# A change to a kernel

A Trainium2 kernel in raw Bass. Each change is traced through the code before it is run; then its result is given, and at the end why.

## The inputs

From the reference program:

~~~python
D_MODEL = 1024
BATCH = 1
SEQ = 1024
DEPTH = 1
HEAD_DIM = 64
A_HEADS = 8
B_HEADS = 8
IDX_HEADS = 8
IDX_DIM = 64
DILATED_PATTERNS = ((128, 1), (512, 4), (2048, 16))
TOPK_MAX = 256
D_A = A_HEADS * HEAD_DIM
D_B = B_HEADS * HEAD_DIM
D_FF = ((8 * D_MODEL + 767) // 768) * 256
ROPE_THETA = 10000.0
RMS_EPS = 1e-6
BLOCK = 128
ATTN_SCALE = HEAD_DIM ** -0.5
IDX_SCALE = (IDX_DIM ** -0.5) * (IDX_HEADS ** -0.5)
IN_SPLITS = (D_A, D_A, D_A, D_B, HEAD_DIM, HEAD_DIM, IDX_HEADS * IDX_DIM, IDX_DIM, IDX_HEADS, D_MODEL, D_MODEL)
IN_OFFSETS = tuple(int(o) for o in np.cumsum(IN_SPLITS)[:-1])
D_IN = int(sum(IN_SPLITS))
MLA_HEADS = 4
MLA_NOPE = 128
MLA_ROPE = 64
MLA_V = 128
Q_LORA = D_MODEL // 4
KV_LORA = D_MODEL // 8
MLA_QK = MLA_NOPE + MLA_ROPE
MLA_WIDTH = MLA_HEADS * MLA_V
DIFF_HEADS = 4
DIFF_D = 64
DIFF_V = 2 * DIFF_D
DIFF_QK_WIDTH = DIFF_HEADS * 2 * DIFF_D
DIFF_WIDTH = DIFF_HEADS * DIFF_V
MIX_WIDTH = MLA_WIDTH + DIFF_WIDTH
D_FF_2 = 4 * D_MODEL
def setup_inputs(seed=0):
    out = dict(first_inputs(seed))
    for name, value in second_inputs(seed + 1).items():
        if name != "x":
            out[name + "_2"] = value
    return out
def setup_inputs(seed=0):
    import zlib
    import numpy as np
    out = dict(_drawn_inputs(seed))
    spreads = {}
    factors = {'norm_mix': 4.861,
     'norm_ffn': 2.951,
     'attn_norm_w_2': 2.816,
     'q_a_norm_w_2': 8.0,
     'kv_a_norm_w_2': 8.0,
     'mla_q_norm_w_2': 8.0,
     'mla_k_norm_w_2': 8.0,
     'diff_q_norm_w_2': 5.674,
     'diff_k_norm_w_2': 6.226,
     'diff_out_norm_w_2': 41.178,
     'mlp_norm_w_2': 9.195}
    for name, (base, spread) in spreads.items():
        noise = np.random.default_rng([zlib.crc32(name.encode()), seed]).standard_normal(out[name].shape)
        drawn = base * np.exp(spread * noise) if base else spread * noise
        out[name] = __import__('jax').numpy.asarray(drawn.astype(out[name].dtype))
    for name, factor in factors.items():
        out[name] = (out[name] * factor).astype(out[name].dtype)
    return out
~~~

## The kernel

This version passes the check below. Parts that the changes do not touch are left out, as marked.

~~~python
from contextlib import ExitStack
import math
import numpy as np
import concourse.bass as bass
from concourse import mybir
F32 = mybir.dt.float32
F32R = mybir.dt.float32r
I32 = mybir.dt.int32
ACT = mybir.ActivationFunctionType
ALU = mybir.AluOpType
AX = mybir.AxisListType
P = 128
T = 1024
D = 1024
QT = T // P
DC = D // P
HALF = 512
CH = P * DC
HD = 64
# ... lines 20 to 23 left out
ATTN_SCALE = HD ** -0.5
# ... lines 25 to 59 left out
    def mark(self, *key, by=1):
        self.count += by
        self.known[key] = self.count
        return self.sem, by
    def at(self, *key):
        return self.sem, self.known.get(key, 1) if self.known is not None else 1
# ... lines 66 to 75 left out
def _emit(nc, ctx, known, a):
    base0 = (nc.sbuf_base + 63) // 64 * 64
    def at(name, offset, shape, dt=F32):
        return nc.alloc_sbuf_tensor_at(name, shape, dt, offset=base0 + offset)
    K = 1024
    G1, G2, WB, M0, X0, R0 = 0, 64 * K, 128 * K, 152 * K, 152 * K + 7424, 184 * K + 7424
    g1h, g1l = at("g1_hi", G1, [P, DC, T], F32R), at("g1_lo", G1 + 32 * K, [P, DC, T], F32R)
    g2h, g2l = at("g2_hi", G2, [P, DC, T], F32R), at("g2_lo", G2 + 32 * K, [P, DC, T], F32R)
    w_raw = [at(f"w_raw{s}", WB + 4 * K * s, [P, CH]) for s in range(2)]
    w_hi = [at(f"w_hi{s}", WB + 8 * K + 4 * K * s, [P, CH], F32R) for s in range(2)]
# ... lines 86 to 92 stand in the diff
    eps_c = at("eps_c", M0 + 6400, [P, 1])
    lam_v = at("lam_v", M0 + 6464, [HD, 8])
    lam_e = at("lam_e", M0 + 6528, [P, 4])
    mn, mnp = at("mn", M0 + 6592, [P, 8]), at("mn_part", M0 + 6624, [P, 8])
    sm = at("sm", M0 + 6656, [P, 8])
    rc = at("rc", M0 + 6720, [P, 8])
    wiT = at("wiT", M0 + 6848, [P, QT, 8])
    tab = at("tab", M0 + 7104, [HD, 4])
    edge, above = at("edge", M0 + 7168, [P, QT]), at("above", M0 + 7200, [P, QT])
    flip, spare = at("flip", M0 + 7232, [P, QT], I32), at("spare", M0 + 7264, [P, QT])
    xres = at("x_res", X0, [P, DC, T])
    ya = at("y_a", X0, [P, 4, T])
    yb = at("y_b", X0 + 16 * K, [P, 4, T])
    cosr, sinr = at("cos_r", R0, [P, T]), at("sin_r", R0 + 4 * K, [P, T])
    rot1, rot2 = at("rot1", R0 + 8 * K, [P, T]), at("rot2", R0 + 12 * K, [P, T])
    qab = [at(f"qa{s}", G2 + 4 * K * s, [P, T]) for s in range(2)]
    kab = [at(f"ka{s}", G2 + 8 * K + 4 * K * s, [P, T]) for s in range(2)]
# ... lines 110 to 132 left out
    tabf, tabh = at("tab_full", M0 + 7296, [HD, 8]), at("tab_hi", M0 + 7328, [HD, 8], F32R)
# ... lines 134 to 154 left out
    mpt = [at(f"mpt{s}", G1 + o * K, [P, HALF]) for s, o in enumerate((12, 14, 44))]
    cqf = [at(f"cqf{s}", X0 + o * K, [P, T]) for s, o in enumerate((12, 20, 24))]
    sqc = [at(f"sq_c{s}", o, [P, T]) for s, o in enumerate((X0 + 16 * K, R0, G2))]
    clh = [at(f"cl_hi{s}", o * K, [P, T], F32R) for s, o in enumerate((32, 92, 100))]
    cll = [at(f"cl_lo{s}", o * K, [P, T], F32R) for s, o in enumerate((40, 96, 104))]
    rkv = at("r_kv", G1 + 48 * K, [P, T])
    cos2, sin2, turned = at("cos_2", G2 + 44 * K, [P, T]), at("sin_2", G2 + 48 * K, [P, T]), at("cos_part", G2 + 60 * K, [P, T])
    swapped = [at(f"sin_part{s}", G2 + o * K, [P, T]) for s, o in enumerate((24, 8))]
    krz, uqz = at("kr_z", G2 + 52 * K, [P, T]), [at(f"uq_z{p}", G2 + (16 + 4 * p) * K, [P, T]) for p in range(2)]
    krb = at("kr_b", X0 + 28 * K, [P, T])
    mqr = [at(f"mqr{p}", X0 + o * K, [P, T]) for p, o in enumerate((20, 24))]
    def by_head(name, first, later, dt=F32):
        bufs = [at(f"{name}_{n}", o, [P, T], dt) for n, o in enumerate((first, later))]
        return [bufs[h > 0] for h in range(4)]
    sqn, mrt = by_head("sqn", G2 + 44 * K, G1 + 52 * K), by_head("mrt", G2 + 48 * K, G1 + 8 * K)
# ... lines 170 to 175 stand in the diff
        return [bufs[n] for n in (0, 1, 0, 2)]
    HI_Q, LO_Q, HI_K, LO_K = (64, 16, 100), (68, 20, 92), (72, 24, 104), (76, 28, 96)
# ... lines 178 to 180 left out
    rq, rk, rkl, rkz = ([at(f"{name}{s}", G2 + (28 * s + o) * K, [P, T], dt) for s in range(2)] for name, o, dt in (
        ("q_rope_hl", 16, F32R), ("k_rope_hh", 20, F32R), ("k_rope_lo", 24, F32R), ("k_rope", 24, F32)))
    mvb = [at(f"mv{s}", G2 + 56 * K + 4 * K * s, [P, QT, P]) for s in range(2)]
# ... lines 184 to 186 left out
    B_AT = {B11: G2, T1: G2 + 8 * K, B21: G2 + 16 * K, T2: G2 + 24 * K, B22: G1, T4: G1 + 8 * K, T3: G1 + 16 * K}
# ... lines 188 to 190 left out
    crow = [at(f"c{r}", G1 + (24 + 4 * r) * K, [P, T]) for r in range(2)]
# ... lines 192 to 210 left out
    def sig(name):
        return Signal(ctx.enter_context(nc.semaphore(name)), known.setdefault(name, {}))
    w_in_dma = [sig(f"w_loaded{s}") for s in range(2)]
    s_whi, s_wlo = sig("w_hi_done"), sig("w_lo_done")
    s_big = sig("big_done")
    s_rel = sig("big_released")
    s_arel = sig("big_read_act")
# ... lines 218 to 246 left out
    s_gt, s_sg = sig("gate_scaled"), sig("gate_done")
    s_mg, s_mgh, s_mgl = sig("merged"), sig("merged_hi"), sig("merged_lo")
# ... lines 249 to 254 stand in the diff
    s_ur = [[sig(f"up_weights_loaded{s}{t}") for t in range(2)] for s in range(2)]
    s_as, s_ah, s_al = sig("weight_sum"), sig("weight_block_hi"), sig("weight_block_lo")
# ... lines 257 to 343 left out
        stage = "lin" if name == "va0" else "rope"
# ... lines 345 to 405 left out
    def attend(units, filler, late, before=None):
# ... lines 407 to 468 left out
    filler, late = {}, {}
# ... lines 470 to 475 left out
    late[3], late[5] = [("lamp",)], [("lam",)]
# ... lines 477 to 485 left out
    for tiles, after in zip(batches[1:], ranks[1:]):
# ... lines 487 to 514 left out
    add("ss", "final")
    add("ss", "attn2")
# ... lines 517 to 526 left out
    add("dv0")
    add("dnorm", "dk", 0)
    add("v_t", "dv0")
# ... lines 530 to 535 stand in the diff
            27: [("uqr",)],
            28: [("mh", 0), ("mn0", "k", 0)],
            29: [("ksum", 0), ("v_t", "mv0"), ("mn0", "q", 0)],
# ... lines 539 to 542 left out
    carry = attend_pairs([(s, ti) for h in range(4) for s in d_steps[h] for ti in range(2)], filler, early, late)
# ... lines 544 to 549 left out
    early, late = {}, {}
    late[2] = [("dsq", "do", 2)]
    early[4] = [("donorm", 2)]
    late[4] = [("dsq", "do", 3)]
    early[6] = [("donorm", 3)]
    for h in range(3):
        u = 8 * h
        late[u] = [("mh", h + 1)]
        late[u + 1] = [("v_t", f"mv{h + 1}"), ("mn0", "q", h + 1)]
        early[u + 3] = [("mn1", "q", h + 1), ("mn2", "q", h + 1)]
# ... lines 560 to 565 stand in the diff
    carry = attend_pairs([(s, ti) for h in range(4) for s in m_steps[h] for ti in range(2)], {}, early, late)
    last_product(carry)
    add("y2split", 3)
    for j in range(DC):
        add("out2", j)
    add("ss", "mlp2")
# ... lines 572 to 577 left out
    for n in reversed([n for n, x in enumerate(S) if x[0] == "donorm" or (x[0] == "dnorm" and x[2])]):
        S.insert(apply_at(n, *S[n]), ("apply", *S[n]))
    def chunk_of(stage, x):
        if stage in ("rope", "lin"):
            return x[0]
        if stage in ("kiwi", "kbvb", "uqr"):
# ... lines 584 to 588 left out
        if stage in ("up", "mh", "out"):
# ... lines 590 to 595 left out
        elif stage in ("mlp1", "mlp2"):
# ... lines 597 to 688 left out
    def nb_of(key):
        return nb["f"] if key == "attn2" else nb["x" if key == "mix" else "r"]
# ... lines 691 to 697 left out
    def out_norm(h):
        return (sqy, rty) if h < 2 else (sqo, rto)
    def ss_of(key):
        return nb_of(key)["ss"]
# ... lines 702 to 728 left out
    def _(pe):
# ... lines 730 to 760 left out
        def passes(out, m, slot, terms, first=0, last=None):
            total = 3 * len(terms)
            for p in range(first, total if last is None else last):
                col, hi, lo, ready = terms[p // 3]
                if ready is not None and p % 3 == 0:
                    pe.wait_ge(*ready)
# ... lines 767 to 771 left out
        def weight_job(name, key, m, terms, by=s_rel, end=True):
# ... lines 773 to 783 left out
        def chunk_terms(xh, xl, n=DC, k0=0, ready=None, col=0):
            return [(col + P * k, xh[:, k0 + k, :], xl[:, k0 + k, :], ready(k) if ready else None) for k in range(n)]
        def full_product(key, by, terms, ready=None):
            out = take(key, by)
            for n, (w, x) in enumerate(terms):
                if ready is not None and n == len(terms) - 1:
                    pe.wait_ge(*ready)
                for h in range(2):
                    ins = pe.matmul(out[:, HALF * h:HALF * h + HALF], w, x[:, HALF * h:HALF * h + HALF],
                                    start=n == 0, stop=n == len(terms) - 1)
# ... lines 794 to 800 stand in the diff
            for b in range(QT // per_bank):
                if tn[0] >= 2:
                    pe.wait_ge(s_te.sem, tn[0] - 1)
# ... lines 804 to 810 left out
        pe.wait_ge(*s_mm.at("ones"))
# ... lines 812 to 817 left out
        for stage, *x in S:
            if stage == "biasrow":
                pe.wait_ge(*s_dv.at("onehot"))
                pe.wait_ge(*s_mm.at("tabr"))
                for q in range(2):
                    out = take(("br", q), s_arel)
                    for b in range(2):
                        ins = pe.matmul(out[0:8, HALF * b:HALF * b + HALF], tabr[:, :],
                                        ohr[:, T * q + HALF * b:T * q + HALF * b + HALF], start=True, stop=True)
                    ins.then_inc(*s_big.mark("br", q))
# ... lines 828 to 834 stand in the diff
                if j >= 3:
                    pe.wait_ge(*s_nl.at("mix", j - 3))
                if j % 3 == 2:
# ... lines 838 to 841 left out
            elif stage == "ss":
# ... lines 843 to 845 left out
                        sum_of_squares(key)
                    continue
                if key in ("q_a", "kv_a"):
# ... lines 849 to 858 stand in the diff
                gh, gl = (g1h, g1l) if norm == "mix" else (g2h, g2l)
                first = name in ("qi0", "dv0")
                weight_job(name, (name,), P, chunk_terms(gh, gl, ready=(lambda k: s_nl.at(norm, k)) if first else None),
                           by=s_arel if stage == "rope" else s_rel)
            elif stage == "ahead":
                weave(x[0])
            elif stage == "begin":
                name = weights_at(stage, x)
                gh, gl = (g2h, g2l) if x[0] == "krope" or (x[0] == "lin" and name[0] in "dc") else (g1h, g1l)
                job.update(name=name, key=(name,), m=P, terms=chunk_terms(gh, gl), done=0, bank=None,
                           by=s_rel if gh is g2h or name[:2] == "va" else s_arel)
            elif stage in ("kiwi", "kbvb"):
                weight_job(stage, (stage,), HD + 8 if stage == "kiwi" else P, chunk_terms(g1h, g1l), by=s_arel)
# ... lines 872 to 877 left out
            elif stage == "v_t":
                name, = x
                src = vf if name[0] == "v" else (dvf if name[0] == "d" else mvf[int(name[2])])
                ready = s_rel.at("mh", int(name[2]), "v") if name[0] == "m" else s_rel.at(name)
                if name == "dv0":
                    ready = s_hn.at("dv0")
# ... lines 884 to 1008 left out
            elif stage in BLOCKED:
# ... lines 1010 to 1032 left out
                for q in range(7):
                    pe.wait_ge(*s_blo.at(out_stage, q))
                    if q == 4:
                        pe.wait_ge(*s_arel.at("ss", key))
# ... lines 1037 to 1051 left out
                for gi, (f0, fn) in enumerate(groups1 if one else groups2):
# ... lines 1053 to 1056 left out
                    if gi == 3 and not one:
                        s_big.count = b1
                        for j in range(DC):
                            pe.wait_ge(s_wlo.sem, w1 + j + 1)
                            pe.wait_ge(*(s_rel.at(stage, j - 2) if j >= 2 else s_rel.at(stage, "part", gi - 1, DC - 2 + j)))
                            ready = (lambda k: s_xlo.at(stage, f0 + k)) if j == 0 else None
                            passes(big[(p0 + j) % 2], P, (w1 + j) % 2, chunk_terms(gh, gl, fn, ready=ready)).then_inc(*s_big.mark(stage, j))
# ... lines 1064 to 1068 left out
                    with pe.Fori(0, DC // 2, 1) as i:
                        for u in range(2):
# ... lines 1071 to 1074 left out
                            ready = (lambda k: s_xlo.at(stage, f0 + k)) if u == 0 else (lambda k: None)
                            passes(big[(p0 + u) % 2], P, (w1 + u) % 2, chunk_terms(gh, gl, fn, ready=ready)).then_inc(s_big.sem, 1)
# ... lines 1077 to 1087 left out
            elif stage in ("mlp1", "mlp2"):
# ... lines 1089 to 1094 left out
                for gi, (f0, fn) in enumerate(groups):
# ... lines 1096 to 1112 left out
                    with pe.Fori(0, n_down // 2, 1) as i:
                        for u in range(2):
                            pe.wait_ge(s_wlo.sem, i * 2 + (w1 + u + 1))
                            pe.wait_ge(s_rel.sem, i * 2 + (r1 + u - 1))
                            ready = (lambda k: (s_mgl.sem, a1 + k + 1) if k >= fn - 2 else None) if u == 0 else (lambda k: None)
                            passes(big[(p0 + u) % 2], P, (w1 + u) % 2, chunk_terms(g1h, g1l, fn, ready=ready)).then_inc(s_big.sem, 1)
# ... lines 1119 to 1128 left out
            elif stage == "dnorm":
                which, h = x
                pe.wait_ge(*s_msq.at(which, h))
                sq, _ = head_norm(which, h)
                full_product(("dnorm", which, h), s_arel, [(blocks[:, :], sq[:, :])])
# ... lines 1134 to 1140 stand in the diff
                    weight_job("uqr", ("uqr", pr), P, terms(pr), end=pr == 1)
            elif stage == "mh":
                h, = x
                q = [(P * k, clh[k][:, :], cll[k][:, :], None) for k in range(2)]
                kv = lambda n: [(P * (2 + n), clh[2][:, :], cll[2][:, :], s_nl.at("c", 2))]
                weight_job(f"mh{h}", ("mh", h, "q"), P, q, end=False)
                weight_job(f"mh{h}", ("mh", h, "k"), P, kv(0), end=False)
# ... lines 1148 to 1155 stand in the diff
        pt_log = []
        def split(w):
# ... lines 1158 to 1163 left out
            act.activation(w_hi[w % 2][:, 0:n], w_raw[w % 2][:, 0:n], ACT.Copy).then_inc(*s_whi.mark(w))
        def norm(key, j, xj, ready, gain, dest, free=(), scale=1.0):
            act.wait_ge(*ready)
# ... lines 1167 to 1169 left out
            n = nb_of(key)
            last = key in ("ffn", "mlp2") and j == DC - 1
            for part in ("square", "hi") if last else ("hi", "square"):
                if part == "hi" and dest is not None:
                    act.activation(dest, xj, ACT.Copy, scale=gains[:, g:g + 1]).then_inc(*s_nh.mark(key, j))
                if part == "square":
                    if j >= 2:
                        act.wait_ge(*(s_ssd if key == "attn2" else s_ss).at(key, j - 2))
                    act.activation(n["sq"][j % 2][:, :], xj, ACT.Square, scale=scale).then_inc(*s_sq.mark(key, j))
        def weight_hi(stage, q, n):
# ... lines 1180 to 1187 left out
            act.activation(ah[q][:, :], az[q][:, :] if src is None else src, ACT.Copy).then_inc(*s_ah.mark(stage, q, n))
        def read_bank(key, dest, width, free=()):
# ... lines 1190 to 1195 left out
            act.activation(dest, src, ACT.Copy).then_inc(*s_te.mark(*key))
            tn[0] += 1
        def root(key, mean, dest, free=(), final=None):
# ... lines 1199 to 1205 left out
            act.activation(dest, big[pair[key]][:, :], ACT.Ln, scale=mean, bias=eps_c[:, :]).then_inc(*s_arel.mark(*key))
            act.wait_ge(*s_arel.at(*key))
# ... lines 1208 to 1211 left out
        def take_out(key, rows):
# ... lines 1213 to 1218 left out
            act.activation(zb[0:rows, :], big[pair[key]][0:rows, :], ACT.Copy).then_inc(*s_arel.mark(*key))
            swap_log.append(key)
        exps, scales = [], []
        def scale_next():
# ... lines 1223 to 1225 left out
            for lane, i, m in lanes(st, 0):
                p, c = st["prob"][0][n % 2][:, lane, 0:keys(st, i)], 4 * (n % 2) + 2 * lane
                act.activation(p, p, ACT.Copy, scale=rc[:, c:c + 1]).then_inc(*s_nrm.mark(s, lane))
        def exp_next():
            if exps:
                key, ready, p, c = exps.pop(0)
                act.wait_ge(*s_rel.at(*ready))
                act.activation(p, p, ACT.Exp, scale=-1.0, bias=mn[:, c:c + 1], accum_out=sm[:, c:c + 1]).then_inc(*s_ex.mark(*key))
        act.wait_ge(*s_mm.at("ones"))
        for stage, *x in S:
# ... lines 1236 to 1247 left out
            if stage == "gate":
# ... lines 1249 to 1255 left out
                act.activation(gst(j)[:, :], big[pair[(name,)]][:, :], ACT.Copy).then_inc(*s_arel.mark(name))
            if stage == "iparts":
# ... lines 1258 to 1261 left out
                for m in range(2):
                    r = slice(HD * m, HD * m + HD)
                    act.activation(qst[c % 2][m][r, :], qab[c % 2][r, :], ACT.Copy).then_inc(*s_ih.mark(c, m))
            elif stage == "kparts":
                act.wait_ge(*s_dup.at("kiwi"))
                act.activation(kih[:, :], kib[:, :], ACT.Copy).then_inc(*s_ih.mark("k"))
            elif stage == "biasrow":
                for q in range(2):
                    act.wait_ge(*s_big.at("br", q))
                    act.activation(brow[:, T * q:T * q + T], big[pair[("br", q)]][0:8, :], ACT.Copy).then_inc(*s_arel.mark("br", q))
            elif stage == "lam":
                act.wait_ge(*s_big.at("lam"))
                act.activation(lam_e[:, 0:2], big[pair[("lam",)]][:, 0:2], ACT.Exp).then_inc(*s_arel.mark("lam"))
# ... lines 1275 to 1281 left out
            elif stage == "ss" and x[0] == "attn2":
                t, u = nb["r"]["sq"]
                act.wait_ge(*s_rel.at("ss", "attn2"))
                act.activation(u[:, :], t[:, :], ACT.Ln, scale=1 / D, bias=eps_c[:, :]).then_inc(*s_arel.mark("ln", "attn2"))
                act.wait_ge(*s_arel.at("ln", "attn2"))
                act.activation(u[:, :], u[:, :], ACT.Exp, scale=-0.5).then_inc(*s_r.mark("ss", "attn2"))
# ... lines 1288 to 1303 left out
            elif stage == "idx":
                c, = x
                for hh in range(2):
                    for i in range(2, QT):
# ... lines 1308 to 1312 left out
                        act.activation(rel[rn[0] % 2][:, 0:n], big[pair[key]][:, 0:n], ACT.Relu).then_inc(*s_arel.mark(*key))
# ... lines 1314 to 1357 left out
            elif stage in blocked_outs:
# ... lines 1359 to 1378 left out
                else:
# ... lines 1380 to 1395 left out
                    act.activation(bh[T2][:, jj, :], bz[T2][:, jj, :], ACT.Copy).then_inc(*s_bh.mark(stage, T2, jj))
                    if j == DC - 1:
                        weight_hi(mlp, S4, 0)
            elif stage in BLOCKED:
# ... lines 1400 to 1407 left out
                def read(m, q, dest, scale=1.0):
                    act.wait_ge(s_st.sem, st0 + 7 * m + q + 1)
                    act.activation(dest, tbank[q][:, :], ACT.Copy, scale=scale).then_inc(*s_ar.mark(stage, m, q))
                def act_hi(gi, k):
# ... lines 1412 to 1414 left out
                    act.activation(gh[:, k, :], gl[:, k, :].bitcast(F32), ACT.Copy).then_inc(*s_mgh.mark(stage, f))
                for m in range(NJ):
# ... lines 1417 to 1422 left out
                    else:
                        act.wait_ge(*s_r.at("ss", "ffn" if one else "mlp2"))
                    read(m, 0, crow[1][:, 0:HALF])
                    read(m, 1, crow[1][:, HALF:T], -1.0)
                    if m == 0:
                        act.wait_ge(*s_bf.at(out_stage, T4))
                        act.activation(bh[T4][:, :, :], bz[T4][:, :, :], ACT.Copy).then_inc(*s_bh.mark(out_stage, T4))
# ... lines 1430 to 1432 left out
                        act.activation(bh[T3][:, :, :], bz[T3][:, :, :], ACT.Copy).then_inc(*s_bh.mark(out_stage, T3))
# ... lines 1434 to 1478 left out
            elif stage in ("mlp1", "mlp2"):
# ... lines 1480 to 1482 left out
                for gi, (f0, fn) in enumerate(groups1 if one else groups2):
# ... lines 1484 to 1492 left out
                    with act.Fori(0, n_up // 2, 1) as i:
                        for u in range(2):
# ... lines 1495 to 1497 left out
                            act.activation(w_hi[sl][:, :], w_raw[sl][:, :], ACT.Copy).then_inc(s_whi.sem, 1)
# ... lines 1499 to 1501 left out
                            elif one:
                                act.wait_ge(s_rel.sem, i * 2 + (r0 + 2))
                                act.activation(g1h[:, i, :], tact[:, :], ACT.Copy).then_inc(s_mgh.sem, 1)
                            else:
                                act.wait_ge(s_dv.sem, i * 2 + (v0 + u + 1))
                                act.activation(g1h[:, i * 2 + u, :], tact[:, :], ACT.Copy).then_inc(s_mgh.sem, 1)
# ... lines 1508 to 1517 left out
                    else:
                        l1 = [w_in_dma[s].base("before", w1) for s in range(2)]
                        s_whi.count += DC
                        with act.Fori(0, DC // 2, 1) as i:
                            for u in range(2):
# ... lines 1523 to 1525 left out
                                act.activation(w_hi[sl][:, :], w_raw[sl][:, :], ACT.Copy).then_inc(s_whi.sem, 1)
            elif stage == "dsq" and x[0] != "do":
                which, h = x
                z = (dqb if which == "dq" else dkb)[h % 2]
                sq, _ = head_norm(which, h)
# ... lines 1531 to 1533 left out
                elif h >= 2:
                    act.wait_ge(*s_big.at("donorm", h - 2))
                act.activation(sq[:, :], z[:, :], ACT.Square).then_inc(*s_msq.mark(which, h))
            elif stage == "dsq":
                _, h = x
                act.wait_ge(*s_oe.at(d_steps[h][-1]))
                if h == 3:
                    act.wait_ge(*s_big.at("donorm", 2))
                elif h < 2:
                    act.wait_ge(*s_big.at("dnorm", "dk", h + 1))
                act.activation(out_norm(h)[0][:, :], yd[:, h, :], ACT.Square).then_inc(*s_msq.mark("do", h))
# ... lines 1545 to 1554 left out
            elif stage == "mn0":
# ... lines 1556 to 1558 left out
                sqz, mrz = norm_bufs(which, h)
                if n == 1:
                    act.wait_ge(*s_big.at("ss", "q_a"))
                elif n:
                    act.wait_ge(*s_big.at("mn", *mnorms[n - 1]))
# ... lines 1564 to 1567 left out
                        act.wait_ge(*s_hn.at("mk", h - 1))
                    act.activation(mrt[h][r, :], mqr[h // 2][r, :], ACT.Square)
                else:
# ... lines 1571 to 1576 stand in the diff
                if which == "q":
                    r = slice(HD * (h % 2), HD * (h % 2) + HD)
                    ins = act.activation(rq[h % 2][r, :], qrt[h][r, :], ACT.Copy)
                else:
                    ins = act.activation(rk[h % 2][:, :], rkz[h % 2][:, :], ACT.Copy)
                ins.then_inc(*s_mhi.mark(which, "rope", h))
                act.wait_ge(*s_hn.at(f"m{which}", h))
                hi, z = (qnh, qz) if which == "q" else (knh, kz)
                act.activation(hi[h][:, :], z[h][:, :], ACT.Copy).then_inc(*s_mhi.mark(which, h))
            elif stage == "mn2":
                which, h = x
                n = mnorms.index((which, h))
                root(("mn", which, h), 1 / MLA_QK, norm_bufs(which, h)[1][:, :],
                     [s_hn.at(*(("m" + mnorms[n - 1][0], mnorms[n - 1][1])))] if n > 1 else [])
            if stage == "cnorm":
# ... lines 1592 to 1595 left out
                act.activation(clh[n][:, :], cqf[n][:, :], ACT.Copy, scale=gains[:, g:g + 1]).then_inc(*s_nh.mark("c", n))
                if n == 1:
                    act.wait_ge(*s_rel.at(*final_score(d_steps[2][-1])))
                act.activation(sqc[n][:, :], cqf[n][:, :], ACT.Square).then_inc(*s_sq.mark("c", n))
    @block.vector
    def _(dve):
# ... lines 1602 to 1606 left out
        def rope(key, z, rows, ready):
# ... lines 1608 to 1615 left out
            dve.wait_ge(*ready)
            dve.tensor_tensor(rot1[0:rows, :], z[0:rows, :], cosr[0:rows, :], ALU.mult).then_inc(*s_cos.mark(*key))
        def norm_lo(key, j, xj, gain, hi, lo):
            g = GAINS[gain][0] + j
            dve.wait_ge(*s_nh.at(key, j))
            dve.scalar_tensor_tensor(out=lo, in0=xj, scalar=gains[:, g:g + 1], in1=hi.bitcast(F32), op0=ALU.mult,
                                     op1=ALU.subtract).then_inc(*s_nl.mark(key, j))
        def block_operands(stage, key, j):
            jj = j % 4
            gain = lambda at_j: gains[:, GAINS[key][0] + at_j:GAINS[key][0] + at_j + 1]
            def half_lo(q, at_j, part):
                dve.wait_ge(*s_bh.at(stage, q, at_j % 4))
                dve.scalar_tensor_tensor(out=bl[q][:, at_j % 4, :], in0=xres[:, at_j, part], scalar=gain(at_j),
                                         in1=bh[q][:, at_j % 4, :].bitcast(F32), op0=ALU.mult,
                                         op1=ALU.subtract).then_inc(*s_blo.mark(stage, q))
            if j < 4:
                dve.tensor_tensor(bz[T1][:, jj, :], xres[:, j, 0:HALF], xres[:, j, HALF:T],
                                  ALU.subtract).then_inc(*s_bf.mark(stage, T1, jj))
                half_lo(B11, j, slice(0, HALF))
            else:
# ... lines 1636 to 1640 left out
                dve.tensor_tensor(bl[T1][:, jj, :], bz[T1][:, jj, :], bh[T1][:, jj, :].bitcast(F32),
                                  ALU.subtract).then_inc(*s_blo.mark(stage, T1))
                half_lo(B21, j, slice(0, HALF))
            if j == DC - 1:
                for n in range(4):
                    half_lo(B22, 4 + n, slice(HALF, T))
                for q, at_j in ((T4, 4), (T3, 0)):
                    for n in range(4):
                        dve.scalar_tensor_tensor(out=bz[q][:, n, :], in0=xres[:, at_j + n, 0:HALF], scalar=gain(at_j + n),
                                                 in1=bz[T2][:, n, :], op0=ALU.mult,
                                                 op1=ALU.subtract).then_inc(*s_bf.mark(stage, q))
        def sum_squares_2(j):
            sq, total = nb_of("attn2")["sq"][j % 2][:, :], ss_of("attn2")[:, :]
            dve.wait_ge(*s_sq.at("attn2", j))
            if j == 0:
                dve.tensor_copy(total, sq).then_inc(*s_ssd.mark("attn2", j))
            else:
                dve.wait_ge(*s_ssd.at("attn2", j - 1))
                dve.tensor_tensor(total, total, sq, ALU.add).then_inc(*s_ssd.mark("attn2", j))
# ... lines 1660 to 1664 left out
        def out_copied(j):
            dve.wait_ge(*s_big.at("yout", j))
            if j >= 2:
                dve.wait_ge(*s_out[j % 2].at(j - 2))
# ... lines 1669 to 1675 stand in the diff
                dve.wait_ge(*s_cst[3].at())
                g = GAINS["dout"][0]
                step(dve.tensor_scalar(gains[:, g:g + 1], gains[:, g:g + 1], 1.0 - LAM_INIT, None, ALU.mult), "gain")
                g, ga, gb = (GAINS[n][0] for n in ("both", "final", "attn2"))
                step(dve.tensor_tensor(gains[:, g:g + DC], gains[:, ga:ga + DC], gains[:, gb:gb + DC], ALU.mult), "gains")
                dve.tensor_tensor(lam_v[:, 4:6], lam_v[:, 0:4:2], lam_v[:, 1:4:2], ALU.mult).then_inc(*s_mm.mark("lamp"))
            elif stage == "biasrow":
                dve.wait_ge(*s_cst[0].at())
# ... lines 1684 to 1690 stand in the diff
                dve.tensor_tensor(tabr[32:HD, :], tabf[32:HD, :], tabh[32:HD, :].bitcast(F32),
                                  ALU.subtract).then_inc(*s_mm.mark("tabr"))
            elif stage == "lam":
                dve.wait_ge(*s_arel.at("lam"))
                dve.scalar_tensor_tensor(out=lam_e[:, 2:3], in0=lam_e[:, 1:2], scalar=LAM_INIT, in1=lam_e[:, 0:1],
                                         op0=ALU.subtract, op1=ALU.subtract).then_inc(*s_fin.mark("lam"))
# ... lines 1697 to 1713 left out
            elif stage == "ss":
                key, = x
                t, u = nb["r"]["sq"]
                if key == "final":
                    dve.wait_ge(*s_r.at("ss", key))
                    step(dve.tensor_tensor(t[:, :], r_fin[:, :], r_fin[:, :], ALU.mult), "r_fin squared")
                elif key == "attn2":
                    dve.wait_ge(*s_big.at("ss", key))
                    dve.tensor_tensor(t[:, :], big[pair[("ss", key)]][:, :], t[:, :], ALU.mult).then_inc(*s_rel.mark("ss", key))
                    dve.wait_ge(*s_r.at("ss", key))
                    step(dve.tensor_tensor(r_rep[:, :], r_fin[:, :], u[:, :], ALU.mult), "r of both")
                else:
                    dve.wait_ge(*s_r.at("ss", key))
# ... lines 1727 to 1760 left out
            elif stage == "cnorm":
# ... lines 1762 to 1764 left out
                dve.scalar_tensor_tensor(out=cll[n][:, :], in0=cqf[n][:, :], scalar=gains[:, g:g + 1], in1=clh[n][:, :].bitcast(F32),
                                         op0=ALU.mult, op1=ALU.subtract).then_inc(*s_nl.mark("c", n))
# ... lines 1767 to 1786 left out
            elif stage == "idx":
                c, = x
                dve.wait_ge(*s_te.at("t", "wi", 0))
                for hh in range(2):
                    for i in range(2, QT):
# ... lines 1792 to 1796 left out
                        dve.wait_ge(*s_arel.at(*key))
# ... lines 1798 to 1803 left out
            elif stage == "iparts":
                c, = x
                for m in range(2):
                    r = slice(HD * m, HD * m + HD)
                    dve.wait_ge(*s_ih.at(c, m))
                    dve.tensor_tensor(qil[c % 2][r, :], qab[c % 2][r, :], qst[c % 2][m][r, :].bitcast(F32),
                                      ALU.subtract).then_inc(*s_il.mark(c, m))
            elif stage == "kparts":
                dve.wait_ge(*s_ih.at("k"))
                dve.tensor_tensor(kil[:, :], kib[:, :], kih[:, :].bitcast(F32), ALU.subtract).then_inc(*s_il.mark("k"))
# ... lines 1814 to 1826 left out
            elif stage == "topk":
                if x[0] <= late_pieces < x[1] or x[0] == late_pieces:
                    dve.wait_ge(*s_rot.at("qb2"))
                for n in range(x[0], x[1]):
# ... lines 1831 to 1865 left out
                    else:
# ... lines 1867 to 1870 left out
                        dve.scalar_tensor_tensor(out=tie, in0=order, scalar=spare[:, i:i + 1], in1=tie, op0=ALU.is_gt,
                                                 op1=ALU.mult).then_inc(*s_tk.mark("late", i))
                        dve.wait_ge(*s_tk.at("late", i))
# ... lines 1874 to 1948 left out
            elif stage in ("ysplit", "y2split"):
                for j in x or range(DC):
                    if stage == "y2split":
                        src, hi, lo, key = (ym[:, j, :] if j < 4 else yd[:, j - 4, :]), g1h[:, j, :], g1l[:, j, :], ("y2", j)
                    else:
                        src, hi, lo, key = (ya[:, j, :] if j < 4 else yb[:, j - 4, :]), g2h[:, j, :], g2l[:, j, :], (j,)
# ... lines 1955 to 1976 left out
            elif stage in BLOCKED:
# ... lines 1978 to 1983 left out
                def block_lo(q):
                    dve.wait_ge(*(s_bh.at(out_stage, q, 3) if q == T2 else s_bh.at(out_stage, q)))
                    dve.wait_ge(*s_bf.at(out_stage, T3))
                    dve.tensor_tensor(bl[q][:, :, :], bz[q][:, :, :], bh[q][:, :, :].bitcast(F32),
                                      ALU.subtract).then_inc(*s_blo.mark(out_stage, q))
# ... lines 1989 to 1996 left out
                def act_lo(gi, k):
# ... lines 1998 to 2000 left out
                    dve.tensor_tensor(gl[:, k, :], gl[:, k, :].bitcast(F32), gh[:, k, :].bitcast(F32),
                                      ALU.subtract).then_inc(*s_xlo.mark(stage, f))
# ... lines 2003 to 2117 left out
            elif stage == "x1":
# ... lines 2119 to 2121 left out
                dve.wait_ge(*s_sq.at("attn2", j))
                dve.scalar_tensor_tensor(out=xj, in0=xj, scalar=gains[:, gcol:gcol + 1], in1=r_fin[:, :], op0=ALU.mult,
                                         op1=ALU.mult).then_inc(*s_hn.mark("x1", j))
            elif stage == "apply" or (stage == "dnorm" and not x[1]):
# ... lines 2126 to 2131 left out
                else:
                    h, = x
                    key, gain, z, out = ("donorm", h), "dout", yd[:, h, :], ("do", h)
                rt = head_norm(which, h)[1] if stage == "dnorm" else out_norm(h)[1]
# ... lines 2136 to 2139 left out
            elif stage == "ksum" or (stage == "mn0" and x != ["k", 0]):
                which, h = x if stage == "mn0" else ("k", 0)
                r = slice(HD * (h % 2), HD * (h % 2) + HD)
                rows = r if which == "q" else slice(0, HD)
# ... lines 2144 to 2149 stand in the diff
                g = GAINS[f"m{which}_r"][0]
                mrz = norm_bufs(which, h)[1]
                if which == "q":
# ... lines 2153 to 2164 left out
            elif stage == "mn3" and x[0] == "k":
                h = x[1]
                dve.wait_ge(*s_mhi.at("k", "rope", h))
                dve.tensor_tensor(rkl[h % 2][:, :], rkz[h % 2][:, :], rk[h % 2][:, :].bitcast(F32), ALU.subtract).then_inc(*s_mlk.mark("k", h))
                dve.wait_ge(*s_mhi.at("k", h))
                dve.tensor_tensor(knl[h][:, :], kz[h][:, :], knh[h][:, :].bitcast(F32), ALU.subtract).then_inc(*s_mlk.mark("kr", h))
    @block.gpsimd
    def _(pool):
        def split(w):
# ... lines 2174 to 2177 left out
            pool.tensor_tensor(w_lo[s][:, 0:n], w_raw[s][:, 0:n], w_hi[s][:, 0:n].bitcast(F32), ALU.subtract).then_inc(*s_wlo.mark(w))
# ... lines 2179 to 2183 left out
        def weight_lo(stage, n, q):
# ... lines 2185 to 2189 left out
            pool.tensor_tensor(al[q][:, :], az[q][:, :] if src is None else src, ah[q][:, :].bitcast(F32),
                               ALU.subtract).then_inc(*s_al.mark(stage, n, q))
# ... lines 2192 to 2209 left out
        def add_squares(key, j):
# ... lines 2211 to 2214 left out
            sq = n["sq"][j % 2][:, :]
# ... lines 2216 to 2244 left out
        for stage, *x in S:
# ... lines 2246 to 2251 left out
            elif stage == "gate":
                z, name = gst(x[0]), chunk_of(stage, x)
                pool.wait_ge(*s_arel.at(name))
# ... lines 2255 to 2268 left out
            elif stage == "mn3" and x[0] == "q":
# ... lines 2270 to 2273 left out
                pool.tensor_tensor(qrl[h][r, :], qrt[h][r, :], rq[h % 2][r, :].bitcast(F32), ALU.subtract).then_inc(*s_mlq.mark("rope", h))
                pool.wait_ge(*s_mhi.at("q", h))
                pool.wait_ge(*s_mlq.at("rope", h))
                pool.tensor_tensor(qnl[h][:, :], qz[h][:, :], qnh[h][:, :].bitcast(F32), ALU.subtract).then_inc(*s_mlq.mark("q", h))
            elif stage == "up":
                j, = x
                pool.wait_ge(*s_mgh.at("m", j))
                pool.tensor_tensor(g1l[:, j, :], ta[:, :], g1h[:, j, :].bitcast(F32), ALU.subtract).then_inc(*s_mgl.mark("m", j))
# ... lines 2282 to 2305 left out
            elif stage in ("mlp1", "mlp2"):
                one = stage == "mlp1"
                for gi, (f0, fn) in enumerate(groups1 if one else groups2):
# ... lines 2309 to 2316 left out
                    with pool.Fori(0, n_up // 2, 1) as i:
                        for u in range(2):
                            sl = (w0 + u + 1) % 2
                            pool.wait_ge(s_whi.sem, i * 2 + (w0 + u + 2))
                            pool.tensor_tensor(w_lo[sl][:, :], w_raw[sl][:, :], w_hi[sl][:, :].bitcast(F32),
                                               ALU.subtract).then_inc(s_wlo.sem, 1)
# ... lines 2323 to 2325 left out
                            elif one:
                                pool.wait_ge(s_mgh.sem, i + (h0 + 1))
                                pool.tensor_tensor(g1l[:, i, :], tact[:, :], g1h[:, i, :].bitcast(F32),
                                                   ALU.subtract).then_inc(s_mgl.sem, 1)
# ... lines 2330 to 2610 left out
~~~

## The check

Each version is built for the chip and then run in the instruction-level simulator with its race detector on. The run must end, and the outputs must be finite and agree with the reference within bounds. A version can fail by a data race, a semaphore race, a deadlock, NaN or inf, wrong values, a read of memory that it has not written, or a refusal by the build. The simulator fills memory that was never written with NaN and refuses most reads of bytes that still belong to an earlier tile.

## Change 1, to the kernel above

~~~diff
--- before.py
+++ after.py
@@ -86,7 +86,7 @@
     w_lo = [at(f"w_lo{s}", WB + 16 * K + 4 * K * s, [P, CH], F32R) for s in range(2)]
     r_rep = at("r_rep", M0, [P, T])
     ident = at("ident_sb", M0 + 4096, [P, P])
-    ones = at("ones_sb", M0 + 4608, [P, P])
+    ones_raw, ones_r = at("ones_raw", M0, [P, P]), at("ones_sb", M0 + 4608, [P, P], F32R)
     blocks = at("blocks_sb", M0 + 5120, [P, P])
     causal = at("causal_sb", M0 + 5632, [P, P])
     gains = at("gains", M0 + 6144, [P, 58])
@@ -170,6 +170,9 @@
     qrt, qrl = (by_head(n, G2 + 52 * K, G1 + 56 * K, dt) for n, dt in (("q_rope", F32), ("q_rope_lo", F32R)))
     sqk, mrk = at("sqn_k", X0 + 16 * K, [P, T]), at("mrt_k", G2 + 8 * K, [P, T])
     norm_bufs = lambda which, h: (sqk, mrk) if (which, h) == ("k", 0) else (sqn[h], mrt[h])
+    sqn_lo, mrt_hi = by_head("sqn_lo", G2 + 44 * K, G1 + 52 * K, F32R), by_head("mrt_hi", G2 + 48 * K, G1 + 8 * K, F32R)
+    sqk_lo, mrk_hi = at("sqn_k_lo", X0 + 16 * K, [P, T], F32R), at("mrt_k_hi", G2 + 8 * K, [P, T], F32R)
+    norm_parts = lambda which, h: (sqk_lo, mrk_hi) if (which, h) == ("k", 0) else (sqn_lo[h], mrt_hi[h])
     mvf = by_head("mv_f", R0, G1 + 36 * K)
     def per_head(name, offsets, dt=F32R):
         bufs = [at(f"{name}{n}", o * K, [P, T], dt) for n, o in enumerate(offsets)]
@@ -249,6 +252,7 @@
     s_yh, s_yl = sig("y_hi"), sig("y_lo")
     s_mm, s_msq = sig("max_prepared"), sig("head_squares")
     s_hn = sig("head_normed")
+    s_sqh, s_sql = sig("head_squares_hi"), sig("head_squares_lo")
     s_mhi, s_mlq, s_mlk, s_mlo = sig("head_hi"), sig("query_lo"), sig("key_lo"), sig("query_rope_lo_placed")
     s_ptu = sig("pt_used")
     s_bf, s_bh, s_blo = sig("block_formed"), sig("block_hi"), sig("block_lo")
@@ -530,6 +534,7 @@
     early = {8 * h + 6: [("dnorm", "dk", h + 1)] for h in range(3)}
     filler[24] = [("krope", "kr", ("tables", "b2"))]
     early[24] = [("cnorm", "cq0")]
+    early[30] = [("mnh", "k", 0), ("mnh", "q", 0)]
     mnorms = [(q, h) for h in range(4) for q in "qk"]
     late = {25: [("cnorm", "cq1"), ("cnorm", "ckv")],
             26: [("ss", "q_a"), ("ss", "kv_a")],
@@ -560,6 +565,9 @@
         early.setdefault(u + 4, []).extend([("mn0", "k", h + 1), ("mn3", "q", h + 1)])
         early[u + 5] = [("mn1", "k", h + 1), ("mn2", "k", h + 1)]
         late[u + 5] = [("mn3", "k", h + 1)]
+    for h in range(3):
+        late.setdefault(8 * h + 2, []).append(("mnh", "q", h + 1))
+        late.setdefault(8 * h + 4, []).append(("mnh", "k", h + 1))
     late[25] = [("y2split", 4), ("y2split", 5)]
     late[27] = [("y2split", 6), ("y2split", 7)]
     late[29] = [("y2split", 0), ("y2split", 1), ("y2split", 2)]
@@ -794,7 +802,7 @@
             ins.then_inc(*s_big.mark(*key))
         def sum_of_squares(key):
             pe.wait_ge(*s_ss.at(key, DC - 2))
-            full_product(("ss", key), s_arel, [(ones[:, :], ss_of(key)[:, :]), (ones[:, :], nb_of(key)["sq"][(DC - 1) % 2][:, :])],
+            full_product(("ss", key), s_arel, [(ones_r[:, :].bitcast(F32), ss_of(key)[:, :]), (ones_r[:, :].bitcast(F32), nb_of(key)["sq"][(DC - 1) % 2][:, :])],
                          ready=s_sq.at(key, DC - 1))
         def to_tokens(name, src, r0, m, ready, per_bank):
             pe.wait_ge(*ready)
@@ -828,7 +836,7 @@
             elif stage == "lam":
                 pe.wait_ge(*s_mm.at("lamp"))
                 out = take(("lam",), s_arel)
-                pe.matmul(out[:, 0:2], ones[0:HD, :], lam_v[:, 4:6], start=True, stop=True).then_inc(*s_big.mark("lam"))
+                pe.matmul(out[:, 0:2], ones_r[0:HD, :].bitcast(F32), lam_v[:, 4:6], start=True, stop=True).then_inc(*s_big.mark("lam"))
             elif stage == "xin":
                 j, = x
                 pe.wait_ge(*s_xl[j].at("xin", j))
@@ -849,10 +857,10 @@
                     parts = (0, 1) if key == "q_a" else (2,)
                     for n in parts:
                         pe.wait_ge(*s_sq.at("c", n))
-                    full_product(("ss", key), s_arel, [(ones[:, :], sqc[n][:, :]) for n in parts])
+                    full_product(("ss", key), s_arel, [(ones_r[:, :].bitcast(F32), sqc[n][:, :]) for n in parts])
                     continue
                 pe.wait_ge(*(s_ssd if key == "attn2" else s_ss).at(key, DC - 1))
-                full_product(("ss", key), s_rel if key == "attn2" else s_arel, [(ones[:, :], ss_of(key)[:, :])])
+                full_product(("ss", key), s_rel if key == "attn2" else s_arel, [(ones_r[:, :].bitcast(F32), ss_of(key)[:, :])])
             elif stage in ("rope", "lin"):
                 name, = x
                 norm = "mix" if name[:2] in ("qi", "va", "qa", "ka", "qb") else "attn2"
@@ -1134,7 +1142,7 @@
             elif stage == "donorm":
                 h, = x
                 pe.wait_ge(*s_msq.at("do", h))
-                full_product(("donorm", h), s_arel, [(ones[:, :], out_norm(h)[0][:, :])])
+                full_product(("donorm", h), s_arel, [(ones_r[:, :].bitcast(F32), out_norm(h)[0][:, :])])
             elif stage == "uqr":
                 terms = lambda pr: [(2 * P * k + P * pr, clh[k][:, :], cll[k][:, :], s_nl.at("c", k)) for k in range(2)]
                 for pr in range(2):
@@ -1148,8 +1156,10 @@
                 weight_job(f"mh{h}", ("mh", h, "v"), P, kv(1))
             elif stage == "mn1":
                 which, h = x
-                pe.wait_ge(*s_mm.at("mn", which, h))
-                full_product(("mn", which, h), s_arel, [(ones[:, :], norm_bufs(which, h)[0][:, :])])
+                lo, hi = norm_parts(which, h)
+                pe.wait_ge(*s_sqh.at("mn", which, h))
+                full_product(("mn", which, h), s_arel, [(ones_r[:, :], hi[:, :]), (ones_r[:, :], lo[:, :])],
+                             ready=s_sql.at("mn", which, h))
     @block.scalar
     def _(act):
         tn, pn, rn = [0], [0], [0]
@@ -1571,6 +1581,10 @@
                     act.wait_ge(*(s_hn.at("mq", h) if h else s_rot.at("uqr", 0)))
                     act.activation(mrz[0:HD, :], krb[0:HD, :], ACT.Square)
                 act.activation(sqz[:, :], (qz if which == "q" else kz)[h][:, :], ACT.Square).then_inc(*s_msq.mark(which, h))
+            elif stage == "mnh":
+                which, h = x
+                act.wait_ge(*s_mm.at("mn", which, h))
+                act.activation(norm_parts(which, h)[1][:, :], norm_bufs(which, h)[0][:, :], ACT.Copy).then_inc(*s_sqh.mark("mn", which, h))
             elif stage == "mn3":
                 which, h = x
                 act.wait_ge(*s_hn.at(f"m{which}r", h))
@@ -1669,7 +1683,9 @@
             for h in range(2):
                 ins = dve.tensor_copy(yst[j % 2][:, 4 * h:4 * h + 4, :].rearrange("p i m -> p (i m)"), (tbank, obank)[j % 2][h][:, :])
             ins.then_inc(*s_rel.mark("yout", j))
-        dve.memset(ones[:, :], 1.0)
+        dve.memset(ones_raw[:, :], 1.0).then_inc(*s_mm.mark("ones_set"))
+        dve.wait_ge(*s_mm.at("ones_set"))
+        dve.tensor_copy(ones_r[:, :], ones_raw[:, :])
         dve.memset(eps_c[:, :], EPS).then_inc(*s_mm.mark("ones"))
         for stage, *x in S:
             if stage == "lamp":
@@ -1684,7 +1700,7 @@
                 dve.wait_ge(*s_mm.at("ones"))
                 step(dve.tensor_copy(ohr[:, :], oh[:, :]), "onehot")
                 for n in range(4):
-                    ins = dve.tensor_scalar(tabf[:, 2 * n:2 * n + 2], ones[0:HD, 0:2], tab[:, n:n + 1], 1.0 / ATTN_SCALE, ALU.mult, ALU.mult)
+                    ins = dve.tensor_scalar(tabf[:, 2 * n:2 * n + 2], ones_r[0:HD, 0:2].bitcast(F32), tab[:, n:n + 1], 1.0 / ATTN_SCALE, ALU.mult, ALU.mult)
                 step(ins, "tf")
                 step(dve.tensor_copy(tabh[:, :], tabf[:, :]), "th")
                 dve.tensor_copy(tabr[0:32, :], tabf[0:32, :])
@@ -2144,6 +2160,11 @@
                 dve.wait_ge(*s_msq.at(which, h))
                 sqz, mrz = norm_bufs(which, h)
                 dve.tensor_tensor(sqz[rows, :], sqz[rows, :], mrz[rows, :], ALU.add).then_inc(*s_mm.mark("mn", which, h))
+            elif stage == "mnh":
+                which, h = x
+                lo, hi = norm_parts(which, h)
+                dve.wait_ge(*s_sqh.at("mn", which, h))
+                dve.tensor_tensor(lo[:, :], norm_bufs(which, h)[0][:, :], hi[:, :].bitcast(F32), ALU.subtract).then_inc(*s_sql.mark("mn", which, h))
             elif stage == "mn2":
                 which, h = x
                 dve.wait_ge(*s_r.at("mn", which, h))
~~~

### Trace

1. Hunks in order.
- `ones` becomes `ones_raw` (F32, at M0) plus `ones_r` (F32R, the old M0+4608).
- New F32R names lie over existing bytes: `sqn_lo` over `sqn`, `mrt_hi` over `mrt`, `sqk_lo` over `sqk`, `mrk_hi` over `mrk`; `norm_parts` picks them.
- Two semaphores are added, `s_sqh` and `s_sql`.
- A new stage `mnh` is queued at `early[30]` for head 0, at `late[8h+2]` (q) and `late[8h+4]` (k).
- Five PE uses of `ones` become `ones_r...bitcast(F32)`.
- `mn1` becomes two F32R products, hi then lo.
- ACT gains `mnh` (hi copy) and DVE gains `mnh` (lo subtraction).
- DVE start-up becomes memset, wait, copy, eps memset; `tabf` reads `ones_r` bitcast.

2. `ones_raw` covers M0 to M0+512, the start of `r_rep` (M0 to M0+4096). Could a write of `r_rep` land before the copy reads it? The copy sits on DVE before `memset(eps_c...)`, whose increment is `mark("ones")`. ACT starts with `act.wait_ge(*s_mm.at("ones"))` and PE with the same wait. The printed `r_rep` write (`"r of both"`) is a DVE instruction far later, behind `s_r` and PE work. `ident` starts at M0+4096, so there is no overlap. Closed for printed lines; other tensors at M0 in the omitted allocations are not visible.

3. Start-up count: `ones_set` is `s_mm` value 1 and DVE waits for it before reading `ones_raw`, which covers the same-engine read-after-write the Trainium skill calls unsafe. `ones` becomes value 2. The eps increment follows the copy on DVE, whose queue the skill describes as strict FIFO, so the wait at 2 covers `ones_r`. Later `s_mm` values shift by one, but `at` looks them up by key from `known`, and every printed `s_mm` increment is on DVE. No literal `s_mm` value appears in the printed text.

4. Operand types. `ones_r` is written by `tensor_copy` through its F32R name, as `ohr` is used in a matmul with `tabr`. The bitcast uses pair F32 with F32 operands (`ss_of`, `sqc`, `out_norm`, `lam_v`). In `mn1` both sides are F32R: `ones_r` with `hi` (written by ACT as `mrt_hi`) and `lo` (written by DVE as `sqn_lo`). All live in SBUF; the DVE subtraction has two SBUF inputs that both start at partition 0, so the quadrant hazard does not arise.

5. Order of stages. For h=0 in the loop, u=0: `late[1]` has `mn0 q 1`, `late[2]` becomes `[dsq do 2, mnh q 1]`, and `early[3]` has `mn1 q 1`. Then `early[4]` is `[donorm 2, mn0 k 1, ...]`, `late[4]` is `[dsq do 3, mnh k 1]`, `early[5]` is `mn1 k 1`. For h=2, u=16: `late[18]`, `early[19]`, `late[20]`, `early[21]`. Does a later assignment erase an added entry? The following printed keys are 25, 27, 29, and the loop's own late keys are u, u+1, u+5; none is 2, 4, 10, 12, 18 or 20. Closed.

6. Head 0: `late[28]` has `mn0 k 0`, `late[29]` has `ksum 0` and `mn0 q 0`, `early[30]` has both `mnh`. The place of `mn1 k 0` and `mn1 q 0` is in the omitted dict lines after 29. The list for key 29 is closed in print, so those come at a later key or later line; they cannot be confirmed to follow `early[30]`, but nothing printed puts them earlier.

7. Handshake for q 1. ACT `mn0` squares into `sqn[1]` and `mrt[1][64:128]`, marks `s_msq`. DVE adds on rows 64:128 and marks `s_mm`. ACT `mnh` waits on that, copies all 128 rows of `sqn` into `mrt_hi`, marks `s_sqh`. DVE waits on `s_sqh`, writes `lo` in place over `sqn`, marks `s_sql`. PE waits on `s_sqh`, issues the hi product for two halves with `start=True`, then `full_product` waits on `s_sql` at n=1 and issues lo with `stop=True`. Each wait refers to something earlier in S on another queue, or to ACT's part of the same stage, and ACT does not wait for DVE's part of that stage, so no cycle appears. The in-place write follows ACT's read through `s_sqh`.

8. Does the hi copy destroy squares still needed? The rope squares in `mrt` are last read by the DVE add, whose `s_mm` increment ACT waits on. Does the root of the same head overwrite hi too early? `root` reads the bank of `("mn", which, h)`, which is marked after PE has read hi and lo. The DVE read of hi precedes `s_sql`, which PE waits on before that mark. The wait on `s_big` inside `root` is in omitted lines, but the Ln read of the bank needs it already.

9. Widened rows: `mn0` writes `mrt` on 64 rows, `mnh` on 128. Could the other rows still hold a root being read? For k 1, `mrt[1]` holds q 1's root, read by DVE in `mn2 q 1` at `early[3]`. DVE's add for k 1 comes at `early[4]`, later on the same queue, and ACT `mnh` waits on it. For q 2 the k 1 root is used at `early[5]`, well before DVE's add at u=8. The omitted part of `mn2` could only matter if another engine read the root; the printed part shows DVE.

10. Widened rows for head 0: `mrt[0]` lies on `sin_2`, `mrk` on `sin_part1`. `mn0 q 0` already writes all 128 rows of `sqn[0]`, which is `cos_2`, and rows 0:64 of `sin_2`, so full-row table reads must have ended by then. `mrk` rows 0:64 were likewise written by the squares of `krb` after `s_rot.at("uqr", 0)`. `knh[0]` at 72K is also `mrk`'s address, but `mn3` writes it after `s_hn.at("mk", 0)`, that is after the root is used. Closed as far as print goes.

11. Reuse of `sqn` for the next norm: ACT `mn0` waits on `s_big.at("mn", *mnorms[n - 1])`, which follows both PE reads. The first `mn0` of head 1 uses the G1 copies, offsets 52K and 8K, which the new names share exactly.

12. Values: hi plus lo restores the square sum, ones are exact in the rounded type, and the sum over 128 partitions into a started bank pair gives the old total to within the precision the other split products use. Every row of hi and lo is written before PE reads it.

13. Weighing: the riskiest access is the full-row ACT write into `mrt_hi`, closed by `act.wait_ge(*s_mm.at("mn", which, h))` behind DVE's in-order reads. The residue is the omitted position of head 0's `mn1` and the omitted allocations. No fault is found; the forecast is a pass.

Verdict before the run: it passes the check (chance of passing: 82 in 100).

### Result

The version passed the check. It also gave the right result on a Trainium2 chip.

## Why change 1 passed

A near version read memory that it had not written, or went out of bounds:

~~~text
RuntimeError: Attempt to read data for sbuf tensor ones_sb_61 (id: 18) accessed memory that's potentially conflicting with
  - ones_r_62 (line 79, 
~~~

From that version to this one:

~~~diff
--- before.py
+++ after.py
@@ -87,5 +87,5 @@
     r_rep = at("r_rep", M0, [P, T])
     ident = at("ident_sb", M0 + 4096, [P, P])
-    ones, ones_r = (at(n, M0 + 4608, [P, P], dt) for n, dt in (("ones_sb", F32), ("ones_r", F32R)))
+    ones_raw, ones_r = at("ones_raw", M0, [P, P]), at("ones_sb", M0 + 4608, [P, P], F32R)
     blocks = at("blocks_sb", M0 + 5120, [P, P])
     causal = at("causal_sb", M0 + 5632, [P, P])
@@ -1684,7 +1684,7 @@
                 ins = dve.tensor_copy(yst[j % 2][:, 4 * h:4 * h + 4, :].rearrange("p i m -> p (i m)"), (tbank, obank)[j % 2][h][:, :])
             ins.then_inc(*s_rel.mark("yout", j))
-        dve.memset(ones_r[:, :].bitcast(F32), 1.0).then_inc(*s_mm.mark("ones_set"))
+        dve.memset(ones_raw[:, :], 1.0).then_inc(*s_mm.mark("ones_set"))
         dve.wait_ge(*s_mm.at("ones_set"))
-        dve.tensor_copy(ones_r[:, :], ones[:, :])
+        dve.tensor_copy(ones_r[:, :], ones_raw[:, :])
         dve.memset(eps_c[:, :], EPS).then_inc(*s_mm.mark("ones"))
         for stage, *x in S:
~~~

The place most easily broken is the set-up of the ones operand, which is now read under a rounded F32R type by `mn1` and as F32 by the other products. Here a single tensor, `ones_r`, owns the bytes at M0+4608, and it is written under its own name by `dve.tensor_copy(ones_r[:, :], ones_raw[:, :])`. Every F32 reader goes through `ones_r[...].bitcast(F32)`, so reads and writes carry the same tensor. The source of the copy is `ones_raw` at M0, bytes of `r_rep`, filled and waited for through `ones_set` before the copy reads it.

The near version gave those bytes two tensors, `ones_sb` (F32) and `ones_r` (F32R). It did the memset through `ones_r[:, :].bitcast(F32)` and then read `ones[:, :]`. The message refuses a read of `ones_sb_61` because the bytes conflict with `ones_r_62`. The copy is the reader: the version that passed differs in no other line and has no name `ones` at all, so no other line of the near version can read it. The semaphore wait did not help, since the rule concerns which tensor last wrote the bytes, not order. The rule comes from the check's text (bytes that still belong to an earlier tile) and the message. The new overlays in the head norms meet the rule too: `hi` and `lo` are each written in full under the name PE reads.

The trace in hindsight. Steps 2 to 4 decided it: `ones_raw` is filled, waited for and copied, and `ones_r` is "written by `tensor_copy` through its F32R name". The rule of names on shared bytes, which the near version broke, is never stated in the trace: step 4 only names the tensor under which each operand of `mn1` is written, which meets the rule, and step 12 only checks that every row is written. Step 6 rested on left-out lines for where `mn1` of head 0 stands; step 2 on left-out allocations near M0; steps 8 and 9 on unprinted parts of `root` and `mn2`. The pass settles these for the simulator, and the chip's right result is reported separately. Step 10's full-row overlay of the tables rested partly on such lines as well.

To carry over. When a change gives existing SBUF bytes a second tensor name or type, check that each read goes through the name that last wrote those bytes, or a bitcast of it; a semaphore between write and read does not replace this.
